# A change to a kernel

A Trainium2 kernel in Tile. Each change is traced through the code before it is run; then its result is given, and at the end why.

## The inputs

From the reference program:

~~~python
D_MODEL = 1024
BATCH = 1
SEQ = 1024
DEPTH = 1
A_HEADS = D_MODEL // 128
A_HEAD_DIM = 64
A_WIDTH = A_HEADS * A_HEAD_DIM
A_PATTERNS = ((128, 1), (512, 4), (2048, 16))
BLK = 128
NEG = -1e30
B_HEADS = D_MODEL // 256
B_EXPAND = 128
B_HEAD_V = 128
B_WIDTH_K = B_HEADS * B_EXPAND
B_WIDTH = B_HEADS * B_HEAD_V
B_CHUNK = 64
FFN_HIDDEN = ((8 * D_MODEL // 3 + 255) // 256) * 256
PLE_DIM = 256
EPS = 1e-6
IN_SIZES = (A_WIDTH, A_WIDTH, A_WIDTH,
            B_WIDTH_K, B_WIDTH_K, B_WIDTH, B_WIDTH,
            D_MODEL, D_MODEL)
IN_TOTAL = sum(IN_SIZES)
IN_SPLITS = [int(s) for s in np.cumsum(IN_SIZES)[:-1]]
kernel_name = "hybrid_dilated_attn_hgrn2_gated_merge"
_first_inputs = setup_inputs
_narrow_inputs = setup_inputs
_drawn_inputs = setup_inputs
def setup_inputs(seed: int = 0) -> dict:
    key = jax.random.key(seed)
    ks = jax.random.split(key, 20)
    nrm = lambda k, shape, fan_in: jax.random.normal(k, shape, jnp.float32) * (fan_in ** -0.5)
    gain = lambda k, shape: 1.0 + 0.01 * jax.random.normal(k, shape, jnp.float32)
    return {
        "x": jax.random.normal(ks[0], (BATCH, SEQ, D_MODEL), jnp.float32),
        "p": jax.random.normal(ks[1], (DEPTH, BATCH, SEQ, PLE_DIM), jnp.float32),
        "norm_mix": gain(ks[2], (DEPTH, D_MODEL)),
        "w_in": nrm(ks[3], (DEPTH, D_MODEL, IN_TOTAL), D_MODEL),
        "hg_lb": 0.1 * jax.random.normal(ks[4], (DEPTH + 1, B_WIDTH_K), jnp.float32),
        "hg_norm": gain(ks[5], (DEPTH, B_HEAD_V)),
        "w_a_up": nrm(ks[6], (DEPTH, A_WIDTH, D_MODEL), A_WIDTH),
        "w_b_up": nrm(ks[7], (DEPTH, B_WIDTH, D_MODEL), B_WIDTH),
        "w_out": nrm(ks[8], (DEPTH, D_MODEL, D_MODEL), D_MODEL),
        "norm_ffn": gain(ks[9], (DEPTH, D_MODEL)),
        "w_gu": nrm(ks[10], (DEPTH, D_MODEL, 2 * FFN_HIDDEN), D_MODEL),
        "w_down": nrm(ks[11], (DEPTH, FFN_HIDDEN, D_MODEL), FFN_HIDDEN),
        "norm_ple": gain(ks[12], (DEPTH, D_MODEL)),
        "w_pe": nrm(ks[13], (DEPTH, PLE_DIM, D_MODEL), PLE_DIM),
        "w_pg": nrm(ks[14], (DEPTH, D_MODEL, D_MODEL), D_MODEL),
        "norm_final": gain(ks[15], (D_MODEL,)),
    }
def setup_inputs(seed=0):
    import zlib
    import numpy as np
    out = dict(_first_inputs(seed))
    spreads = {}
    factors = {}
    for name, (base, spread) in spreads.items():
        noise = np.random.default_rng([zlib.crc32(name.encode()), seed]).standard_normal(out[name].shape)
        drawn = base * np.exp(spread * noise) if base else spread * noise
        out[name] = __import__('jax').numpy.asarray(drawn.astype(out[name].dtype))
    for name, factor in factors.items():
        out[name] = (out[name] * factor).astype(out[name].dtype)
    return out
def setup_inputs(seed=0):
    out = dict(_narrow_inputs(seed))
    wider = {'norm_mix': 8.82, 'hg_norm': 12.0, 'norm_ffn': 9.75, 'norm_ple': 12.0, 'norm_final': 6.44}
    for name, times in wider.items():
        mean = out[name].mean()
        out[name] = (mean + times * (out[name] - mean)).astype(out[name].dtype)
    return out
def setup_inputs(seed=0):
    import zlib
    import numpy as np
    out = dict(_drawn_inputs(seed))
    spreads = {}
    factors = {'norm_ple': 3.035}
    for name, (base, spread) in spreads.items():
        noise = np.random.default_rng([zlib.crc32(name.encode()), seed]).standard_normal(out[name].shape)
        drawn = base * np.exp(spread * noise) if base else spread * noise
        out[name] = __import__('jax').numpy.asarray(drawn.astype(out[name].dtype))
    for name, factor in factors.items():
        out[name] = (out[name] * factor).astype(out[name].dtype)
    return out
~~~

## The kernel

This version passes the check below. Parts that the changes do not touch are left out, as marked.

~~~python
import math
from collections import deque
from contextlib import ExitStack
from itertools import chain, islice
import numpy as np
import concourse.bass as bass
import concourse.tile as tile
from concourse import mybir
from concourse._compat import with_exitstack
F32 = mybir.dt.float32
F32R = mybir.dt.float32r
U8 = mybir.dt.uint8
AF = mybir.ActivationFunctionType
ALU = mybir.AluOpType
PSUM = bass.MemoryType.PSUM
DRAM = bass.MemoryType.DRAM
P = 128
S = 1024
D = 1024
KD = D // P
NTOK = S // P
AW = 512
NPAIR = 4
HB = 4
FH = 2816
NF = FH // P
ORDER = (1, 5, 7, 2, 3, 4, 6)
DOWN_ORDER = (1, 5, 2, 6, 3, 7, 4)
NH = NF // 2
PARTS = ((0, 4), (4, 4), (8, 3))
WARM = 12
NSTART, NTOGETHER = 4, 3
LEAD, EVERY = (1, 1), (1, 2)
Y_ROW, Y_PV, Y_START = (0.4, 0.9), (0.6, 0.8), 0.5
SCALE_A, SCALE_B = 0.9, (1.6, 1.3, 1.3, 1.3, 1.0)
EPS = 1e-6
LEVELS = (1, 2, 4, 8, 16, 32, 64)
V_MIX, V_FFN, V_PLE, V_FIN, V_LB0, V_LB1, V_HGN = 0, 8, 16, 24, 32, 36, 40
NVEC = 41
class Ring:
    count = 0
    def __init__(self, pool, tags):
        self.pool, self.tags, self.n = pool, list(tags), 0
    def next(self, shape, dtype, name):
        tag = self.tags[self.n % len(self.tags)]
        self.n += 1
        Ring.count += 1
        return self.pool.tile(list(shape), dtype, tag=tag, name=f"{name}_{Ring.count}")
class Then:
    def __init__(self, first, n, rest):
        self.rings = [first] * n + [rest]
    def next(self, *args):
        return (self.rings.pop(0) if len(self.rings) > 1 else self.rings[0]).next(*args)
class Filler:
    def __init__(self):
        self.queue, self.credit = deque(), 0.0
    def add(self, gen):
        self.queue.append(gen)
        return gen
    def step(self):
        gen = self.queue[0]
        try:
            return next(gen)
        except StopIteration:
            self.queue.popleft()
            return 0.0
    def run(self, us):
        self.credit += us
        while self.queue and self.credit > 0:
            self.credit -= self.step()
        if not self.queue:
            self.credit = 0.0
    def finish(self, gen=None):
        while self.queue if gen is None else gen in self.queue:
            self.step()
    def along(self, steps, scale):
        for us in steps:
            self.run(us * scale)
def drain(gen):
    for _ in gen:
        pass
def beside(steps, prep):
    for us in steps:
        next(prep, None)
        yield us
    drain(prep)
@with_exitstack
def block_kernel(ctx: ExitStack, tc: tile.TileContext, a: dict, out: bass.AP):
    nc = tc.nc
    pe, dve, act, pool = nc.tensor, nc.vector, nc.scalar, nc.gpsimd
    cp = ctx.enter_context(tc.tile_pool(name="cp", bufs=1))
    sm = ctx.enter_context(tc.tile_pool(name="sm", bufs=8))
    sb = ctx.enter_context(tc.tile_pool(name="sb", bufs=1))
    ps = ctx.enter_context(tc.tile_pool(name="ps", bufs=1, space=PSUM))
    dr = ctx.enter_context(tc.tile_pool(name="dr", bufs=1, space=DRAM))
    def ring(ids):
        return Ring(sb, [f"s{i}" for i in ids])
    def half_ring(ids):
        return Ring(sb, [f"h{i}" for i in ids])
    def pring(*tags):
        return Ring(ps, tags)
    ident = cp.tile([P, P], F32, name="ident")
    ones = cp.tile([P, P], F32, name="ones")
    lmask = cp.tile([P, len(LEVELS), P // 2], U8, name="lmask")
    vec = cp.tile([P, NVEC], F32, name="vec")
    eps = cp.tile([P, 1], F32, name="eps")
    ones_r = cp.tile([P, P], F32R, name="ones_r")
    dve.memset(ones, 1.0)
    act.copy(ones_r, ones)
    dve.memset(eps, EPS)
    def f32(t):
        return t.bitcast(F32)
    RAW, HI, LO = ring(range(0, 3)), ring(range(3, 6)), ring([8, 6, 7])
    def weight(src, shape, hi_ring=None, lo_ring=None):
        raw = RAW.next(shape, F32, "wr")
        nc.sync.dma_start(raw, src)
        hi = (hi_ring or HI).next(shape, F32R, "wh")
        lo = (lo_ring or LO).next(shape, F32R, "wl")
        pool.tensor_scalar(hi, raw, 1.0, 0.0, ALU.mult, ALU.add)
        dve.tensor_sub(lo, raw, f32(hi))
        return hi, lo
    def weight_parts(src, shape):
        raw, hi, lo = RAW.next(shape, F32, "wr"), HI.next(shape, F32R, "wh"), LO.next(shape, F32R, "wl")
        def part(j):
            ks = slice(4 * j, 4 * j + 4)
            nc.sync.dma_start(raw[:, ks], src[:, ks])
            pool.tensor_scalar(hi[:, ks], raw[:, ks], 1.0, 0.0, ALU.mult, ALU.add)
            dve.tensor_sub(lo[:, ks], raw[:, ks], f32(hi)[:, ks])
        return (hi, lo), part
    def gemm_steps(dst, w, x, c0, n, ks, first=True, last=True):
        hi, lo = w
        for k in ks:
            xh, xl = x[k]
            pe.matmul(dst, hi[:, k, :], xh[:, c0 : c0 + n], start=first and k == ks[0], stop=False)
            pe.matmul(dst, hi[:, k, :], xl[:, c0 : c0 + n], start=False, stop=False)
            pe.matmul(dst, lo[:, k, :], xh[:, c0 : c0 + n], start=False, stop=last and k == ks[-1])
            yield 3 * 0.214 * n / 512
    def gemm(*args, **kw):
        drain(gemm_steps(*args, **kw))
    def newton(y, acc, tmp):
        dve.tensor_mul(tmp, y, y)
        dve.scalar_tensor_tensor(tmp, tmp, -0.5, acc, op0=ALU.mult, op1=ALU.mult)
        return dve.scalar_tensor_tensor(y, tmp, 1.5, y, op0=ALU.add, op1=ALU.mult)
    def rstd_rep(dst, sq, bank, inv, t1, t2, first=True):
        pe.matmul(bank, ones, sq, start=first, stop=True)
        act.activation(dst, bank, AF.Abs_reciprocal_sqrt, bias=eps, scale=inv)
        read = act.activation(t1, bank, AF.Identity, bias=eps, scale=inv)
        return read, newton(dst, t1, t2)
    def split(src, hr, lr):
        h, l = hr.next([P, S], F32R, "h"), lr.next([P, S], F32R, "l")
        act.copy(h, src)
        dve.tensor_sub(l, src, f32(h))
        return h, l
    def split_gain(src, gcol, hi, lo):
        act.activation(hi, src, AF.Identity, scale=vec[:, gcol : gcol + 1])
        dve.scalar_tensor_tensor(lo, src, vec[:, gcol : gcol + 1], f32(hi), op0=ALU.mult, op1=ALU.subtract)
    halves = c0, c1 = slice(0, 512), slice(512, 1024)
    def block(slots, src, eng=dve):
        t = slots.next([P, 2, 512], F32R, "B")
        act.copy(t[:, 0], src)
        eng.tensor_sub(t[:, 1], src, f32(t)[:, 0])
        return t[:, 0], t[:, 1]
    def right_b11(f, i, n, slots):
        return block(slots, f[i][:, c0])
    def right_t1(f, i, n, slots, eng=dve):
        dve.tensor_sub(f[i][:, c0], f[i][:, c1], f[i][:, c0])
        return block(slots, f[i][:, c0], eng)
    def right_t3(f, i, n, slots, eng=dve):
        pool.tensor_sub(f[i][:, c1], f[i + n][:, c1], f[i][:, c1])
        return block(slots, f[i][:, c1], eng)
    def right_b21(f, i, n, slots):
        return block(slots, f[i + n][:, c0])
    def right_b22(f, i, n, slots):
        return block(slots, f[i + n][:, c1])
    def right_t4(f, i, n, slots, t2=None, eng=dve):
        if t2 is None:
            t2 = f[i + n][:, c1]
            pool.tensor_sub(t2, t2, f[i][:, c0])
        dve.tensor_sub(f[i + n][:, c0], f[i + n][:, c0], t2)
        return block(slots, f[i + n][:, c0], eng)
    def right_t2(f, i, n, slots, t2=None, eng=dve):
        return block(slots, f[i + n][:, c1] if t2 is None else t2, eng)
    RIGHT = {1: right_b11, 5: right_t1, 7: right_t3, 2: right_b21, 3: right_b22, 4: right_t4, 6: right_t2}
    def product_part(dst, q, right, more, first, last):
        for k, (bh, bl) in enumerate(right):
            end = last and k == len(right) - 1
            pe.matmul(dst, q[:, 0, k], bh, start=first and not more and k == 0, stop=False, skip_group_check=more)
            pe.matmul(dst, q[:, 0, k], bl, start=False, stop=False, skip_group_check=more)
            pe.matmul(dst, q[:, 1, k], bh, start=False, stop=end, skip_group_check=more)
    def winograd(units, qr, sr, after=()):
        def lefts():
            for src0, src1, n in units:
                w0, w1 = RAW.next([P, 2 * n, P], F32, "w0"), RAW.next([P, 2 * n, P], F32, "w1")
                nc.sync.dma_start(w0, src0)
                nc.sync.dma_start(w1, src1)
                a11, a12, a21, a22 = w0[:, :n], w0[:, n:], w1[:, :n], w1[:, n:]
                s12, s34 = sr.next([P, 2, n, P], F32, "s12"), sr.next([P, 2, n, P], F32, "s34")
                s1, s2, s3, s4 = s12[:, 0], s12[:, 1], s34[:, 0], s34[:, 1]
                pool.tensor_add(s1, a21, a22)
                pool.tensor_sub(s3, a11, a21)
                pool.tensor_sub(s2, s1, a11)
                pool.tensor_sub(s4, a12, s2)
                left = {1: a11, 2: a12, 3: s4, 4: a22, 5: s1, 6: s2, 7: s3}
                for m in ORDER:
                    q = qr.next([P, 2, n, P], F32R, "q")
                    act.copy(q[:, 0], left[m])
                    dve.tensor_sub(q[:, 1], left[m], f32(q)[:, 0])
                    yield q
        left_gen, ahead, unit_gen = chain(lefts(), after), [], iter(enumerate(units))
        banks = (pring("b0", "b1", "b2", "ov"), pring("pt0", "pt1", "sp"))
        def lead():
            ahead.extend(islice(left_gen, len(qr.tags) - len(ahead)))
        def next_left():
            lead()
            return ahead.pop(0)
        def product(dst, n, right, more):
            product_part(dst, next_left(), right[:n], more, True, True)
        def unit(right, tr):
            i, (_, _, n) = next(unit_gen)
            if i % 2 == 0:
                b1, b2, b3, b4 = (banks[0].next([P, 512], F32, "u") for _ in range(4))
            else:
                b1, b2 = (banks[1].next([P, 512], F32, "u") for _ in range(2))
                b34 = banks[1].next([P, 2, 512], F32, "u")
                b3, b4 = b34[:, 0], b34[:, 1]
            m, v = tr.next([P, 2, 512], F32, "m"), tr.next([P, 2, 512], F32, "v")
            bank = {1: b1, 2: b1, 3: b4, 4: b3, 5: b4, 6: b2, 7: b3}
            kept = {1: m[:, 0], 5: m[:, 1]}
            m57, u = v[:, 0], v[:, 1]
            for j in ORDER:
                product(bank[j], n, right[j], j in (2, 3, 4))
                if j in kept:
                    act.copy(kept[j], bank[j])
                if j == 7:
                    dve.tensor_add(m57, b3, kept[5])
                if j == 6:
                    dve.tensor_add(u, b2, kept[1])
                yield j, {2: b1, 3: b4, 4: b3, 7: m57, 6: u}.get(j)
        return unit, next_left, lead
    H = ring(range(9, 25))
    SQ = ring([47])
    MS = pring("pt0")
    TMP = ring([37, 38])
    EV = half_ring([0, 1, 2])
    sg_dram = dr.tile([16, P, S], F32, name="sg_dram")
    def gate_row(j):
        return (j % 2) * 8 + j // 2
    XR, SQT = ring(range(25, 33)), ring([39, 40])
# ... lines 249 to 251 left out
    scratch = cp.tile([P, 1], F32, name="scratch")
    act.activation(scratch, eps, AF.Square)
    warm = MS.next([P, 512], F32, "warm")
    for _ in range(WARM):
        pe.matmul(warm[:, :P], ones, ones, start=True, stop=True)
    w_start = [weight_parts(a["w_in"][20 + t], [P, KD, P]) for t in range(NTOGETHER)]
    both = ps.tile([P, 2, 512], F32, tag="sp", name="start")
    banks = [ps.tile([P, 512], F32, tag=t, name=f"start_{t}") for t in ("b0", "b1", "b2", "ov")]
    banks = [banks[:2], banks[2:], [both[:, 0], both[:, 1]]]
    TB = {5: (33, 34, 35, 36), 7: (41, 42, 43, 44), 4: (25, 26, 27, 45), 6: (32, 29, 30, 48)}
    right = {j: [None] * 4 for j in TB}
    def start_rights(j, i):
        for k in {5: (i,), 7: (i + 4,)}.get(j, ()):
            act.activation(xr8[k], xr8[k], AF.Identity, scale=vec[:, V_MIX + k : V_MIX + k + 1])
        right[j][i] = RIGHT[j](xr8, i, 4, ring([TB[j][i]]))
    def latest(engine):
        return next(i for i in reversed(nc.cur_bb.bb.instructions) if i.engine == engine)
    for k in range(KD):
        xr = XR.next([P, S], F32, "xr")
        h, l = H.next([P, S], F32R, "xh"), H.next([P, S], F32R, "xl")
        for c, cs in enumerate(halves if k == 0 else [slice(0, S)]):
            nc.sync.dma_start(xr[:, cs], a["xT"][k][:, cs])
            if k == 0:
# ... lines 275 to 279 left out
            split_gain(xr[:, cs], V_MIX + k, h[:, cs], l[:, cs])
        xg.append((h, l))
        xr8.append(xr)
        if k == 0:
            w_start[2][1](0)
# ... lines 285 to 292 left out
        for ((hi, lo), _), bs in zip(w_start, banks):
            for b, cs in zip(bs, halves):
                pe.matmul(b, hi[:, k, :], h[:, cs], start=k == 0, stop=False)
                pe.matmul(b, hi[:, k, :], l[:, cs], start=False, stop=False)
                pe.matmul(b, lo[:, k, :], h[:, cs], start=False, stop=k == KD - 1)
        if k == 6:
            nc.sync.dma_start(ident, a["ident"])
# ... lines 300 to 302 left out
    rs = ring([46]).next([P, S], F32, "rs")
    t1, t2 = TMP.next([P, S], F32, "t"), TMP.next([P, S], F32, "t")
    for c in range(2):
        cs = slice(c * 512, c * 512 + 512)
        scale_read, _ = rstd_rep(rs[:, cs], sqs[:, cs], MS.next([P, 512], F32, "ms"), 1.0 / D, t1[:, cs], t2[:, cs])
    with tc.issue_after(last_sum.ins):
        w_next = weight(a["w_in"][20 + NTOGETHER], [P, KD, P], ring([45]), ring([48]))
# ... lines 310 to 313 left out
    banks.append([ps.tile([P, 512], F32, tag=t, name=f"start_{t}") for t in ("pt1", "pt0")])
    for b, cs in zip(banks[-1], halves):
        gemm(b, w_next, xg, cs.start, 512, range(KD))
    GT = ring([37, 38, 39])
    for t, bs in enumerate(banks):
        ev = GT.next([P, S], F32, "gt")
        for c, cs in enumerate(halves):
            emptied = dve.tensor_mul(ev[:, cs], bs[c], rs[:, cs])
            first_emptied = emptied if t < 2 else first_emptied
        nc.sync.dma_start(sg_dram[gate_row(t)], ev)
    MM = pring("b0", "b1", "b2", "sp", "ov")
    QK, VR, PT = ring(range(25, 34)), ring([39, 37, 38, 40, 36, 2, 5, 7]), ring([45, 48])
    PR = (ring([34, 35]), ring(range(41, 45)))
    OT = half_ring([3])
    ya_dram = dr.tile([NPAIR, P, S], F32, name="ya_dram")
    yb_dram = dr.tile([HB, P, S], F32, name="yb_dram")
    qk_dram = dr.tile([2 * NPAIR, P, S], F32, name="qk_dram")
    hg_dram = {n: dr.tile([HB, P, S], F32, name=f"hg{n}_dram") for n in "fkqg"}
    def proj_chunk(dst, w, c):
        cs = slice(c * 512, c * 512 + 512)
        b = MM.next([P, 512], F32, "mm")
        yield from gemm_steps(b, w, xg, c * 512, 512, range(KD))
        dve.tensor_mul(dst, b, rs[:, cs])
    def qk_parts(p, h, res):
# ... lines 338 to 341 left out
        for cs in halves:
            raw = EV.next([P, 512], F32, "qr")
            for o in both:
                nc.sync.dma_start(raw[o], qk_dram[2 * p][rows, cs])
            yield
            act.copy(q[:, cs], raw)
            act.copy(kh[:, cs], f32(kl)[:, cs])
            yield
            dve.tensor_sub(q[64:, cs], raw[64:], f32(q)[64:, cs])
            dve.tensor_sub(kl[:, cs], f32(kl)[:, cs], f32(kh)[:, cs])
            yield
    def nat_gemm(b, wts, t):
        ts_ = slice(t * P, (t + 1) * P)
        for k in range(KD):
            hi, lo = wts[k // 4]
            xh, xl = xg[k]
            pe.matmul(b, xh[:, ts_], hi[:, k % 4, :], start=(k == 0), stop=False)
            pe.matmul(b, xh[:, ts_], lo[:, k % 4, :], start=False, stop=False)
            pe.matmul(b, xl[:, ts_], hi[:, k % 4, :], start=False, stop=(k == KD - 1))
            yield 3 * 0.107
    def v_gemm(half, vs):
        wts = [weight(a["w_v"][half, j], [P, 4, 256]) for j in range(2)]
        for t in range(NTOK):
            if t % 2 == 0:
                vs.append(VR.next([P, 2, 4, 2, 64], F32R, "v"))
            v = vs[-1]
            b = MM.next([P, 512], F32, "mm")[:, :256]
# ... lines 369 to 374 left out
            )
    def gate_gemm(j, w=None):
        w = w or weight(a["w_in"][20 + j], [P, KD, P])
        for c in range(2):
            ev = EV.next([P, 512], F32, "gt")
            yield from proj_chunk(ev, w, c)
            nc.sync.dma_start(sg_dram[gate_row(j)][:, c * 512 : c * 512 + 512], ev)
    SEG = {1: (256,), 2: (256,), 3: (384,), 4: (512,), 5: (512, 256), 6: (512, 256), 7: (512, 384), 8: (512, 512)}
    def attend_rows(g, qkh, rows):
        q, kh, kl = qkh
        pr2 = None
        for i in range(4 * g, 4 * g + 4):
            n = (i + 1) * P
            sp = ps.tile([P, S], F32, tag="sp", name=f"sp{Ring.count}")
# ... lines 389 to 401 left out
            m = sm.tile([P, 1], F32, tag="m", name="m")
            den = sm.tile([P, 1], F32, tag="den", name="den")
            rd = sm.tile([P, 1], F32, tag="rd", name="rd")
# ... lines 405 to 413 left out
    def attend_values(p, h, g, rows, vs):
        hh = (2 * p + h) % 4
        s_, o_ = slice(64 * h, 64 * h + 64), slice(64 - 64 * h, 128 - 64 * h)
        ov = ps.tile([P, 512], F32, tag="ov", name=f"ov{p}{h}{g}")
        nj = 4 * g + 4
        def pv(j, c0, pth):
            lv = vs[j // 2][:, j % 2, hh].rearrange("p a d -> p (a d)")
            pe.matmul(ov[:, c0:], lv, pth[:, 0, c0:], start=(j == 0), stop=False)
            pe.matmul(ov[:, c0:], lv, pth[:, 1, c0:], start=False, stop=(j == nj - 1))
        behind = None
        for j in range(nj):
            i0 = max(0, j - 4 * g)
            pt = ps.tile([P, 512], F32, tag=f"pt{j % 2}", name=f"pt{p}{h}{g}{j}")
# ... lines 427 to 442 left out
    def together(values, rows, lead, every):
        yield from islice(rows, lead)
        for n, us in enumerate(values):
            yield us
            if n % every == every - 1:
                yield from islice(rows, 1)
        yield from rows
    HP = pring("sp", "pt0", "pt1", "ov")
    VN = ring([39, 37, 38, 40])
    FR, QR, GR, KR = ring([25, 29]), ring([26, 30]), ring([27, 28]), ring([33, 34])
    GS, AR = ring([31, 32]), ring([41, 7])
    QD, KN, ST = ring([42, 43]), ring([44]), ring([45])
    N1, N2, N3 = ring([48]), ring([47]), ring([36])
    def ib_gemm(half, vn):
        wts = [weight(a["w_ib"][half, j], [P, 4, 256]) for j in range(2)]
        vn += [VN.next([P, 4, 256], F32, "vn") for _ in range(2)]
        for t in range(NTOK):
            b = MM.next([P, 512], F32, "mm")[:, :256]
            yield from nat_gemm(b, wts, t)
            act.activation(vn[t // 4][:, t % 4, :], b, AF.Identity, scale=rn[:, t : t + 1])
    def hg_parts(hd):
        res = {n: r.next([P, S], F32, n) for n, r in (("f", FR), ("k", KR), ("q", QR), ("g", GR))}
        for n, t in res.items():
            nc.sync.dma_start(t, hg_dram[n][hd])
        return res
# ... lines 468 to 482 left out
    def double(hl, res):
        view = lambda t: t.rearrange("p (n two h) -> p n two h", two=2, h=hl)
        whole = res["whole"][hl].rearrange("p (n two) -> p n two", two=2)
        kv, qv = view(res["k"]), view(res["qd"])
        eng = pool if hl == LEVELS[-1] else dve
        for t, half in ((kv, 0), (qv, 1)):
            by = whole[:, :, 1 - half : 2 - half]
            eng.tensor_mul(t[:, :, half, :], t[:, :, half, :], by if hl == 1 else by.to_broadcast([P, S // (2 * hl), hl]))
# ... lines 491 to 549 left out
        t1, t2 = N1.next([P, S], F32, "t1"), N2.next([P, S], F32, "t2")
# ... lines 551 to 568 left out
    lb, oml = cp.tile([P, HB], F32, name="lb"), cp.tile([P, HB], F32, name="oml")
    e0, e1 = cp.tile([P, HB], F32, name="e0"), cp.tile([P, HB], F32, name="e1")
# ... lines 571 to 580 left out
    right[1], right[2], right[3] = (
        [(h[:, cs], l[:, cs]) for h, l in xg[k0 : k0 + 4]] for k0, cs in ((0, c0), (4, c0), (4, c1))
    )
    for j in range(NTOGETHER + 1, NSTART):
        drain(gate_gemm(j))
    units = [(j, j + 1) for j in range(0, 20, 2)]
    proj_unit, _, proj_lead = winograd([(a["w_in"][i], a["w_in"][j], 4) for i, j in units], ring(range(3, 8)), Then(ring([40, 47]), 2, ring([28, 31])))
    with tc.issue_after(first_emptied.ins), tc.issue_after(scale_read.ins):
        proj_lead()
# ... lines 590 to 595 left out
    TG, EO = ring([37, 38, 39]), ring([40, 47, 8])
    def proj_dst(j):
        if j < 8:
            return qk_dram[j]
        return hg_dram["fg"[j % 2]][j // 2 - 4] if j < 16 else hg_dram["q"][j - 16]
    rn = cp.tile([P, NTOK], F32, name="rn")
    for tiles in units:
        done = dict(proj_unit(right, TG))
        e0, e1 = (EO.next([P, S], F32, "pj") for _ in range(2))
        dve.tensor_add(e0[:, c1], done[3], done[6])
        dve.tensor_add(e1[:, c0], done[4], done[6])
        pool.tensor_add(e1[:, c1], done[7], done[6])
        if tiles[0] < 8:
            dve.scalar_tensor_tensor(e0[:, c0], done[2], -0.125, rs[:, c0], op0=ALU.mult, op1=ALU.mult)
            dve.scalar_tensor_tensor(e0[:, c1], e0[:, c1], -0.125, rs[:, c1], op0=ALU.mult, op1=ALU.mult)
        else:
            dve.tensor_mul(e0[:, c0], done[2], rs[:, c0])
            dve.tensor_mul(e0[:, c1], e0[:, c1], rs[:, c1])
        pool.tensor_mul(e1, e1, rs)
        if 8 <= tiles[0] < 16:
            hd = tiles[0] // 2 - 4
            k = EO.next([P, S], F32, "k")
            act.activation(e0, e0, AF.Sigmoid)
            pool.tensor_scalar(e0, e0, oml[:, hd : hd + 1], lb[:, hd : hd + 1], ALU.mult, ALU.add)
            pool.tensor_scalar(k, e0, -1.0, 1.0, ALU.mult, ALU.add)
            nc.sync.dma_start(hg_dram["k"][hd], k)
            for cs in halves:
# ... lines 623 to 632 left out
    MA, YA = ring(range(17, 25)), ring(range(9, 17))
    ya, ma = [], []
    def gates_a(d0):
        for d in range(d0, d0 + 4):
            ma.append(MA.next([P, S], F32, "ma"))
            nc.sync.dma_start(ma[d], sg_dram[d])
        for m in ma[d0:]:
            act.activation(m, m, AF.Sigmoid)
    def ya_parts():
        for j in range(NPAIR):
            yr = RAW.next([P, S], F32, "yr")
            nc.sync.dma_start(yr, ya_dram[j])
            ya.append(split(yr, YA, YA))
        yield 0.0
    def merge_a(d):
        w = weight(a["w_up"][d][:, :4], [P, 4, P])
        if d % 4 == 0:
            gates_a(d)
        m = ma[d]
        for c, cs in enumerate(halves):
            b = MM.next([P, 512], F32, "mm")
            yield from gemm_steps(b, w, ya, c * 512, 512, range(4))
            dve.tensor_mul(m[:, cs], b, m[:, cs])
    fill = Filler()
    gates = iter(range(NSTART, 16))
    def add_gates(n=None):
        for j in islice(gates, n):
            fill.add(gate_gemm(j))
# ... lines 661 to 663 left out
    MM = pring("b0", "b1", "b2")
    NB = ring([47]).next([P, S], F32, "nb")
    nc.sync.dma_start(NB, a["nb"])
    drain(v_gemm(0, vs[0]))
    RAW, HI, LO = ring([0, 1]), ring([3, 4]), ring([8, 6])
# ... lines 669 to 672 left out
    groups = [(p, h, g) for p in range(NPAIR) for h in range(2) for g in range(2)]
    for (p, h, g), after in zip(groups, groups[1:] + [None]):
        if (p, h, g) == (2, 0, 0):
            fill.finish(v_last)
# ... lines 677 to 679 left out
        prep = iter(())
        if p + 1 < NPAIR and g == 1:
            prep = qk_parts(p + 1, h, qk)
        if p == 3 and (h, g) == (1, 0):
            hg = [hg_parts(0)]
        if p == 3 and (h, g) == (1, 1):
            prep = hg_start(hg[0])
        next_rows, ahead = [], iter(())
        if after:
            p1, h1, g1 = after
            ahead = attend_rows(g1, qk[p1, h1], next_rows)
        values = attend_values(p, h, g, rows, vs[p // 2])
        fill.along(beside(together(values, ahead, LEAD[g], EVERY[g]), prep), SCALE_A)
        rows = next_rows
    fill.finish(ib_last)
    RAW, HI, LO = ring([0, 1, 2]), ring([3, 4, 5]), ring([8, 6])
    def overlapped(hd):
        front = chain(hg_start(hg[hd]) if hd else (), hg_scores(hg[hd])) if hd < HB else iter(())
        if hd:
            for us in hg_output(hd - 1, vn[(hd - 1) // 2], **hg[hd - 1]):
                yield us
                yield from islice(front, 1)
        if hd + 1 < HB:
            hg.append(hg_parts(hd + 1))
        yield from front
    add_gates()
# ... lines 706 to 713 left out
    MM = pring("b0", "b1", "b2", "sp", "pt0", "pt1", "ov")
    def mm():
        return MM.next([P, 512], F32, "mm")
    LO = ring([8, 6, 7])
    YB, SG, MH = ring([27, 33, 37, 39, 31, 32, 43, 44]), ring([35, 36, 34, 40]), ring(range(9, 25))
    yb, mx, later = [], [], []
    def split_half(src, hl, cs):
        act.copy(hl[0][:, cs], src[:, cs])
        dve.tensor_sub(hl[1][:, cs], src[:, cs], f32(hl[0])[:, cs])
    for j in range(HB):
        yr = RAW.next([P, S], F32, "yr")
        nc.sync.dma_start(yr, yb_dram[j])
        yb.append(split(yr, YB, YB))
    for d in range(KD):
        w = weight(a["w_up"][d][:, 4:], [P, 4, P])
# ... lines 729 to 732 left out
        for cs in halves:
            b = mm()
            gemm(b, w, yb, cs.start, 512, range(4))
            dve.tensor_mul(sb_[:, cs], b, sb_[:, cs])
            (dve if d > 4 else pool).tensor_add(sb_[:, cs], sb_[:, cs], ma[d][:, cs])
            later.append((sb_, hl, cs))
            if len(later) > 1:
                split_half(*later.pop(0))
        mx.append(hl)
    split_half(*later.pop())
    x1_dram = dr.tile([KD, P, S], F32, name="x1_dram")
    act_dram = dr.tile([NF, P, S], F32, name="act_dram")
    def pair(r, name):
        return [r.next([P, 512], F32, name) for _ in range(2)]
    def square(d, c, x, sums, sq_ring, eng):
        if d == 0:
            act.activation(sums[c], x, AF.Square)
        else:
            sq = sq_ring.next([P, 512], F32, "sq")
            act.activation(sq, x, AF.Square)
            eng.tensor_add(sums[c], sums[c], sq)
    def token_scale(rs, sums, tmps):
        for c in range(2):
            rstd_rep(rs[c], sums[c], mm(), 1.0 / D, tmps[0], tmps[1])
    RS = dict(zip(ORDER, [list(range(j, j + 4)) for j in (35, 39, 43, 9, 13, 17, 21)]))
    SUMS, RS2 = half_ring([0, 1]), half_ring([2, 3])
    XS, XG = ring([25, 26]), ring(range(27, 35))
    SLOTS = {j: ring(r) for j, r in RS.items()}
    sums = pair(SUMS, "sums")
    xs, right = [None] * KD, {j: [] for j in ORDER}
    for d in (0, 4, 1, 5, 2, 6, 3, 7):
        x = XS.next([P, S], F32, "x1")
        nc.sync.dma_start(x, a["xT"][d])
        w = weight(a["w_out"][d], [P, KD, P])
        bs = [mm(), mm()]
        if d == 0:
            for b, cs in zip(bs, halves):
                gemm(b, w, mx, cs.start, 512, range(KD - 1), last=False)
        for b, cs in zip(bs, halves):
            gemm(b, w, mx, cs.start, 512, range(KD - 1 if d == 0 else 0, KD), first=d > 0)
            dve.tensor_add(x[:, cs], b, x[:, cs])
        nc.sync.dma_start(x1_dram[d], x)
        g = XG.next([P, S], F32, "xg")
        xs[d] = g
        for c, cs in enumerate(halves):
            act.activation(g[:, cs], x[:, cs], AF.Identity, scale=vec[:, V_FFN + d : V_FFN + d + 1])
        for j in ORDER[:2] if d < 4 else ORDER[2:3]:
            right[j].append(RIGHT[j](xs, d % 4, 4, SLOTS[j]))
        if d >= 4:
            f = xs[d - 4]
            pool.tensor_sub(f[:, c0], g[:, c1], f[:, c0])
        for c, cs in enumerate(halves):
            square(d, c, x[:, cs], sums, RS2, pool)
    for j in ORDER[3:]:
        t2 = [(xs[i][:, c0],) if j in (4, 6) else () for i in range(4)]
        right[j] = [RIGHT[j](xs, i, 4, SLOTS[j], *t2[i]) for i in range(4)]
    first_dram = dr.tile([NH, P, 2, 512], F32, name="first_dram")
    second_dram = dr.tile([NH, P, 2, 512], F32, name="second_dram")
    t_dram = {j: dr.tile([NH, P, 512], F32, name=f"t{j}_dram") for j in (5, 7, 4, 6)}
    down_src = {1: first_dram[:, :, 0], 2: second_dram[:, :, 0], 3: second_dram[:, :, 1]}
    down_src.update({j: t for j, t in t_dram.items()})
    S_SLOTS = [ring([i]) for i in range(16, 22)]
    def down_lefts():
        need = {1: ((0, 0),), 5: ((1, 0), (1, 1)), 2: ((0, 1),), 6: ((0, 0),), 3: ((0, 1),), 7: ((0, 0), (1, 0)), 4: ((1, 1),)}
        sums = {}
        for j in DOWN_ORDER:
            for d in range(4):
                for p, (k0, n) in enumerate(PARTS):
                    raw = RAW.next([P, 2, n, P], F32, "w")
                    for i, (row, half) in enumerate(need[j]):
                        nc.sync.dma_start(raw[:, i], a[f"w_dn{p}"][d + 4 * row, half])
                    x, src = raw[:, 0], raw[:, 0]
                    if j == 5:
                        if p == 0:
                            sums[d, 0] = S_SLOTS[d].next([P, 2, n, P], F32, "s")
                        if p == 2 and d % 2 == 0:
                            sums[d, 2] = S_SLOTS[4 + d // 2].next([P, 2, n, P], F32, "s")
                    if j in (5, 6, 3):
                        src = sums[d - d % 2, 2][:, d % 2] if p == 2 else sums[d, 0][:, p]
                        if j == 5:
                            dve.tensor_add(src, x, raw[:, 1])
                        elif j == 6:
                            dve.tensor_sub(src, src, x)
                        else:
                            dve.tensor_sub(src, x, src)
                    if j == 7:
                        dve.tensor_sub(src, x, raw[:, 1])
                    q = QR.next([P, 2, n, P], F32R, "q")
                    act.copy(q[:, 0], src)
                    dve.tensor_sub(q[:, 1], src, f32(q)[:, 0])
                    yield q
    T, QR = ring([29, 30, 31, 34, 8]), ring(range(3, 8))
    ffn_unit, next_left, _ = winograd(
        [(a["w_gu"][2 * ft], a["w_gu"][2 * ft + 1], 4) for ft in range(NF)], QR, ring([47, 48]), down_lefts()
    )
    BT, TT, TH = ring([25, 26]), ring([27]), half_ring([0, 1])
    DOWN_SLOTS = ring([28, 32, 33] + RS[1] + RS[5]), ring(RS[7] + RS[2] + RS[3][:3])
    STAGE = ring([26, 27])
    def down_rights(n, right):
        for i0 in range(0, NH, 2):
            m = min(2, NH - i0)
            t = STAGE.next([P, 2, 512], F32, "st")
            nc.sync.dma_start(t[:, :m], down_src[DOWN_ORDER[n]][i0 : i0 + m].rearrange("i p t -> p i t"))
            for i in range(m):
                right.append(block(DOWN_SLOTS[n % 2], t[:, i]))
                yield
    rs, down_right = None, {n: [] for n in range(len(DOWN_ORDER))}
    for ft in range(NF):
        done = {}
        if ft == NF - 1:
            ahead = down_rights(0, down_right[0])
        for j, r in ffn_unit(right, T):
            done[j] = r
            if ft == NF - 1:
                for _ in islice(ahead, {1: 6, 5: 5}.get(j, 0)):
                    pass
            if j == 2 and rs is not None:
                gs = T.next([P, S], F32, "gs")
                dve.tensor_mul(gs[:, c0], r, rs[0])
                act.activation(gs[:, c0], gs[:, c0], AF.Silu)
        if rs is None:
            rs = pair(RS2, "rs")
            t = ring([33]).next([P, 2, 512], F32, "t")
            token_scale(rs, sums, [t[:, 0], t[:, 1]])
            gs = T.next([P, S], F32, "gs")
            dve.tensor_mul(gs[:, c0], done[2], rs[0])
            act.activation(gs[:, c0], gs[:, c0], AF.Silu)
        us = T.next([P, S], F32, "us")
        if ft >= NH:
            bt = BT.next([P, 2, 512], F32, "bt")
            nc.sync.dma_start(bt[:, 0], first_dram[ft - NH, :, 1])
            nc.sync.dma_start(bt[:, 1], t_dram[5][ft - NH])
        dve.tensor_add(gs[:, c1], done[3], done[6])
        dve.tensor_mul(gs[:, c1], gs[:, c1], rs[1])
        act.activation(gs[:, c1], gs[:, c1], AF.Silu)
        dve.tensor_add(us[:, c0], done[4], done[6])
        pool.tensor_add(us[:, c1], done[7], done[6])
        dve.tensor_mul(us[:, c0], us[:, c0], gs[:, c0])
        dve.tensor_mul(us[:, c1], us[:, c1], gs[:, c1])
        halves_of = us.rearrange("p (c t) -> p c t", c=2)
        if ft < NH:
            t1 = TH.next([P, 512], F32, "t1")
            nc.sync.dma_start(first_dram[ft], halves_of)
            dve.tensor_sub(t1, us[:, c1], us[:, c0])
            nc.sync.dma_start(t_dram[5][ft], t1)
        else:
            i = ft - NH
            nc.sync.dma_start(second_dram[i], halves_of)
            t23, t4 = TT.next([P, 2, 512], F32, "t23"), TH.next([P, 512], F32, "t4")
            dve.tensor_sub(t23[:, 0], us[:, c1], bt[:, 1])
            dve.tensor_sub(t4, us[:, c0], t23[:, 0])
            pool.tensor_sub(t23[:, 1], us[:, c1], bt[:, 0])
            nc.sync.dma_start(t_dram[6][i], t23[:, 0])
            nc.sync.dma_start(t_dram[4][i], t4)
            nc.sync.dma_start(t_dram[7][i], t23[:, 1])
    XA, KEEP, OUT = ring([29, 30, 31, 34, 16, 17, 18, 19]), [ring([22, 23]), ring([24, 25])], ring([8, 48])
    xa, sums, x3 = {}, pair(SUMS, "sums"), {}
    SQ2 = ring([47])
    X3 = ring(RS[7] + RS[2] + [13, 14, 15, 20, 21, 24, 25, 26])
    def bank_set(n):
        if n == 0:
            return [ps.tile([P, 512], F32, tag=t, name=f"dn{t}{Ring.count}") for t in ("b0", "b1", "b2", "ov")]
        two = ps.tile([P, 2, 512], F32, tag="sp", name=f"dnsp{Ring.count}")
        one = [ps.tile([P, 512], F32, tag=t, name=f"dn{t}{Ring.count}") for t in ("pt0", "pt1")]
        return [*one, two[:, 0], two[:, 1]]
    def kept_tiles(r, name):
        pairs = [r.next([P, 2, 512], F32, name) for _ in range(2)]
        return [pairs[d // 2][:, d % 2] for d in range(4)]
    def residual(i):
        xa[i] = XA.next([P, S], F32, "xa")
        nc.sync.dma_start(xa[i], x1_dram[i])
        return xa[i]
    def next_norm(i, c):
        if i not in x3:
            x3[i] = X3.next([P, S], F32R, "xh"), X3.next([P, S], F32R, "xl")
        x, cs = xa[i][:, halves[c]], halves[c]
        split_gain(x, V_PLE + i, x3[i][0][:, cs], x3[i][1][:, cs])
        square(i, c, x, sums, SQ2, pool)
    def down_result(j, d, b):
        if j == 1:
            act.copy(u[d], b)
        if j == 5:
            act.copy(m57[d], b)
        if j == 2:
            t = OUT.next([P, 512], F32, "t")
# ... lines 918 to 922 left out
        if j == 3:
            t = OUT.next([P, 512], F32, "t")
            dve.tensor_add(t, b, u[d])
            dve.tensor_mul(t, t, rs[1])
            dve.tensor_add(xa[d][:, c1], xa[d][:, c1], t)
        if j == 7:
            t, x = OUT.next([P, 512], F32, "t"), residual(d + 4)
            dve.tensor_add(m57[d], b, m57[d])
            dve.tensor_add(t, m57[d], u[d])
            dve.tensor_mul(t, t, rs[1])
            dve.tensor_add(x[:, c1], x[:, c1], t)
            dve.tensor_mul(u[d], u[d], rs[0])
            pool.tensor_add(x[:, c0], x[:, c0], u[d])
        if j == 4:
            t, x = OUT.next([P, 512], F32, "t"), xa[d + 4]
# ... lines 938 to 940 left out
    banks = {}
    for n, j in enumerate(DOWN_ORDER):
        if j in (1, 5, 6, 7):
            banks[j] = bank_set(1 if j == 5 else 0)
        b, more = banks[{2: 1, 3: 5, 4: 7}.get(j, j)], j in (2, 3, 4)
        ahead = down_rights(n + 1, down_right[n + 1]) if n + 1 < len(DOWN_ORDER) else iter(())
        for d in range(4):
            for p, (k0, m) in enumerate(PARTS):
                product_part(b[d], next_left(), down_right[n][k0 : k0 + m], more, p == 0, p == len(PARTS) - 1)
            down_result(j, d, b[d])
# ... lines 951 to 959 left out
    PX, PW = ring([41, 23, 47, 48]), ring([38, 42, 28, 7])
    WH, WL = ring([3, 4, 33, 35]), ring([5, 6, 36, 37])
    RF, T4 = ring([27, 22]), ring([8, 32, 39, 40])
    px = []
    for k in range(2):
        pr = RAW.next([P, S], F32, "pr")
        nc.sync.dma_start(pr, a["pT"][k])
        px.append(split(pr, PX, PX))
    wpe = [weight(a["w_pe"][j], [P, 2, 512], PW, PW) for j in range(2)]
    rs = None
    sumf, rf = RF.next([P, S], F32, "sumf"), RF.next([P, S], F32, "rf")
    def ple(d, w, c0, n):
        nonlocal rs
        cs = slice(c0, c0 + n)
        b = mm()[:, :n]
        gemm(b, w, x3, c0, n, range(KD))
        if rs is None:
            rs = pair(RS2, "rs3")
            token_scale(rs, sums, [T4.next([P, 512], F32, "t") for _ in range(2)])
        hi, lo = wpe[d // 4]
        o = (d % 4) * P
# ... lines 981 to 984 left out
        act.activation(t, t, AF.Sigmoid)
        if d == KD - 1 and c0 + n == S:
            act.activation(scratch, t[:, :1], AF.Abs_reciprocal_sqrt)
            g, t = t, T4.next([P, 512], F32, "t")[:, :n]
        else:
            g = t
        dve.tensor_mul(t, b2, g)
        x = xa[d][:, cs]
        dve.tensor_add(x, x, t)
        if d == 0:
            act.activation(sumf[:, cs], x, AF.Square)
        else:
            if d == KD - 1 and c0 + n == S:
                dve.tensor_mul(t, x, x)
            else:
                act.activation(t, x, AF.Square)
            if d < KD - 1:
                pool.tensor_add(sumf[:, cs], sumf[:, cs], t)
        act.activation(x, x, AF.Identity, scale=vec[:, V_FIN + d : V_FIN + d + 1])
        return t
    OS = ring([25, 26])
    later = []
    def finish(c0, n, t, last):
        cs = slice(c0, c0 + n)
        t1, t2 = (T4.next([P, 512], F32, "t")[:, :n] for _ in range(2))
        b = mm()[:, :n]
        pe.matmul(b, ones, sumf[:, cs], start=True, stop=False)
        rstd_rep(rf[:, cs], t, b, 1.0 / D, t1, t2, first=False)
        if last:
            for j in range(2):
                o = OS.next([P, 4, n], F32, "o")
                for d in range(4):
                    (pool if d == 3 else dve).tensor_mul(o[:, d, :], xa[4 * j + d][:, cs], rf[:, cs])
                nc.sync.dma_start(out[4 * j : 4 * j + 4, :, cs].rearrange("d p t -> p d t"), o)
            return
        def scaled(d):
            x = xa[d][:, cs]
            (pool if d % 2 else dve).tensor_mul(x, x, rf[:, cs])
            nc.sync.dma_start(out[d][:, cs], x)
        later.extend((scaled, d) for d in range(KD))
    for d in range(4):
        w = weight(a["w_pg"][d], [P, KD, P], WH, WL)
        for cs in halves:
# ... lines 1028 to 1030 left out
    for c0, n in ((0, 512), (512, 256), (768, 256)):
# ... lines 1032 to 1048 left out
        right = np.arange(P).reshape(-1, 2, h)[:, 1].reshape(1, -1)
        lm.append((s // (2 * h) == right // (2 * h)) & (s % (2 * h) < h))
    lm = np.stack(lm, 1)
    return nb, lm.astype(np.float32), np.eye(P, dtype=np.float32)
def _tiles(w):
    k, n = w.shape
    return np.ascontiguousarray(w.reshape(k // P, P, n // P, P).transpose(2, 1, 0, 3))
def _strips(w):
    return np.ascontiguousarray(w.reshape(2, 4, P, 2, 256).transpose(3, 0, 2, 1, 4))
# ... lines 1058 to 1064 left out
    gu = _tiles(i["w_gu"][0]).reshape(2, NF, P, KD, P).transpose(1, 0, 2, 3, 4).reshape(2 * NF, P, KD, P)
# ... lines 1066 to 1087 left out
def kernel(**inputs):
# ... lines 1089 to 1092 left out
    args = {
        k: nc.dram_tensor(k, v.shape, mybir.dt.from_np(v.dtype), kind="ExternalInput").ap() for k, v in arrays.items()
    }
    o = nc.dram_tensor("outT", (KD, P, S), F32, kind="ExternalOutput").ap()
# ... lines 1097 to 1102 left out
~~~

## The check

Each version is built for the chip and then run in the instruction-level simulator with its race detector on. The run must end, and the outputs must be finite and agree with the reference within bounds. A version can fail by a data race, a semaphore race, a deadlock, NaN or inf, wrong values, a read of memory that it has not written, or a refusal by the build. The simulator fills memory that was never written with NaN and refuses most reads of bytes that still belong to an earlier tile. Tile gives a tile its slot at its first write; tiles of one tag take their slots in the order in which the code first writes them, while other ready work may be reordered; a deadlock over slots is found when the kernel is built.

## Change 1, to the kernel above

~~~diff
--- before.py
+++ after.py
@@ -187,12 +187,21 @@
             pe.matmul(dst, q[:, 0, k], bh, start=first and not more and k == 0, stop=False, skip_group_check=more)
             pe.matmul(dst, q[:, 0, k], bl, start=False, stop=False, skip_group_check=more)
             pe.matmul(dst, q[:, 1, k], bh, start=False, stop=end, skip_group_check=more)
-    def winograd(units, qr, sr, after=()):
+    def winograd(units, qr, sr, after=(), early=False):
         def lefts():
-            for src0, src1, n in units:
-                w0, w1 = RAW.next([P, 2 * n, P], F32, "w0"), RAW.next([P, 2 * n, P], F32, "w1")
-                nc.sync.dma_start(w0, src0)
-                nc.sync.dma_start(w1, src1)
+            def load(src, n, name):
+                w = RAW.next([P, 2 * n, P], F32, name)
+                nc.sync.dma_start(w, src)
+                return w
+            def split_left(x, n):
+                q = qr.next([P, 2, n, P], F32R, "q")
+                act.copy(q[:, 0], x)
+                dve.tensor_sub(q[:, 1], x, f32(q)[:, 0])
+                return q
+            second = None
+            for i, (src0, src1, n) in enumerate(units):
+                w0 = second if early and i == 1 else load(src0, n, "w0")
+                w1 = load(src1, n, "w1")
                 a11, a12, a21, a22 = w0[:, :n], w0[:, n:], w1[:, :n], w1[:, n:]
                 s12, s34 = sr.next([P, 2, n, P], F32, "s12"), sr.next([P, 2, n, P], F32, "s34")
                 s1, s2, s3, s4 = s12[:, 0], s12[:, 1], s34[:, 0], s34[:, 1]
@@ -201,11 +210,11 @@
                 pool.tensor_sub(s2, s1, a11)
                 pool.tensor_sub(s4, a12, s2)
                 left = {1: a11, 2: a12, 3: s4, 4: a22, 5: s1, 6: s2, 7: s3}
-                for m in ORDER:
-                    q = qr.next([P, 2, n, P], F32R, "q")
-                    act.copy(q[:, 0], left[m])
-                    dve.tensor_sub(q[:, 1], left[m], f32(q)[:, 0])
-                    yield q
+                for m in ORDER[1:] if early and i == 1 else ORDER:
+                    yield split_left(left[m], n)
+                    if early and i == 0 and m == ORDER[1]:
+                        second = load(units[1][0], n, "w0")
+                        yield split_left(second[:, :n], n)
         left_gen, ahead, unit_gen = chain(lefts(), after), [], iter(enumerate(units))
         banks = (pring("b0", "b1", "b2", "ov"), pring("pt0", "pt1", "sp"))
         def lead():
@@ -760,7 +769,7 @@
     SLOTS = {j: ring(r) for j, r in RS.items()}
     sums = pair(SUMS, "sums")
     xs, right = [None] * KD, {j: [] for j in ORDER}
-    for d in (0, 4, 1, 5, 2, 6, 3, 7):
+    for d in range(KD):
         x = XS.next([P, S], F32, "x1")
         nc.sync.dma_start(x, a["xT"][d])
         w = weight(a["w_out"][d], [P, KD, P])
@@ -776,16 +785,14 @@
         xs[d] = g
         for c, cs in enumerate(halves):
             act.activation(g[:, cs], x[:, cs], AF.Identity, scale=vec[:, V_FFN + d : V_FFN + d + 1])
-        for j in ORDER[:2] if d < 4 else ORDER[2:3]:
-            right[j].append(RIGHT[j](xs, d % 4, 4, SLOTS[j]))
         if d >= 4:
-            f = xs[d - 4]
-            pool.tensor_sub(f[:, c0], g[:, c1], f[:, c0])
+            t2 = xs[d - 4][:, c0]
+            pool.tensor_sub(t2, g[:, c1], t2)
+        for j in (1, 5) if d < 4 else (7, 2, 3, 6, 4):
+            sums_there = (t2,) if j in (4, 6) else ()
+            right[j].append(RIGHT[j](xs, d % 4, 4, SLOTS[j], *sums_there))
         for c, cs in enumerate(halves):
-            square(d, c, x[:, cs], sums, RS2, pool)
-    for j in ORDER[3:]:
-        t2 = [(xs[i][:, c0],) if j in (4, 6) else () for i in range(4)]
-        right[j] = [RIGHT[j](xs, i, 4, SLOTS[j], *t2[i]) for i in range(4)]
+            square(d, c, x[:, cs], sums, RS2, dve)
     first_dram = dr.tile([NH, P, 2, 512], F32, name="first_dram")
     second_dram = dr.tile([NH, P, 2, 512], F32, name="second_dram")
     t_dram = {j: dr.tile([NH, P, 512], F32, name=f"t{j}_dram") for j in (5, 7, 4, 6)}
@@ -823,7 +830,7 @@
                     yield q
     T, QR = ring([29, 30, 31, 34, 8]), ring(range(3, 8))
     ffn_unit, next_left, _ = winograd(
-        [(a["w_gu"][2 * ft], a["w_gu"][2 * ft + 1], 4) for ft in range(NF)], QR, ring([47, 48]), down_lefts()
+        [(a["w_gu"][2 * ft], a["w_gu"][2 * ft + 1], 4) for ft in range(NF)], QR, ring([47, 48]), down_lefts(), early=True
     )
     BT, TT, TH = ring([25, 26]), ring([27]), half_ring([0, 1])
     DOWN_SLOTS = ring([28, 32, 33] + RS[1] + RS[5]), ring(RS[7] + RS[2] + RS[3][:3])
@@ -836,12 +843,15 @@
             for i in range(m):
                 right.append(block(DOWN_SLOTS[n % 2], t[:, i]))
                 yield
+    g0, g1 = ffn_unit(right, T), ffn_unit(right, T)
+    begun = [next(g0), next(g0)], [next(g1)]
+    first_units = [chain(begun[0], g0), chain(begun[1], g1)]
     rs, down_right = None, {n: [] for n in range(len(DOWN_ORDER))}
     for ft in range(NF):
         done = {}
         if ft == NF - 1:
             ahead = down_rights(0, down_right[0])
-        for j, r in ffn_unit(right, T):
+        for j, r in first_units.pop(0) if first_units else ffn_unit(right, T):
             done[j] = r
             if ft == NF - 1:
                 for _ in islice(ahead, {1: 6, 5: 5}.get(j, 0)):
~~~

### Trace

1. The hunks, in order.
 - `winograd` gains `early=False`. `lefts()` gets the helpers `load` (RAW ring) and `split_left` (the `qr` ring). With `early`, unit 1's `w0` is loaded and its left 1 is yielded after unit 0's left 5.
 - The w_out loop order changes from (0,4,1,5,...) to 0..7.
 - The right factors 2, 3, 6, 4 move inside that loop for d >= 4. They use SLOTS tags s9..s24.
 - `square` gets `dve` instead of `pool` for the accumulation.
 - The ffn call passes `early=True`; the projection call keeps False.
 - Before the ft loop, g0 is advanced twice and g1 once. Unit 1 therefore takes tags from T (s31, s34) and from banks[1] (pt0, pt1, sp) early. The loop consumes `first_units`.

2. Are lefts and products still in the same order? ORDER = (1,5,7,2,3,4,6). Yields: u0.1, u0.5, u1.1, u0.7, u0.2, u0.3, u0.4, u0.6, then u1.5, u1.7 and so on. Consumption: `next(g0)` twice takes u0.1 and u0.5, and `next(g1)` takes u1.1. The rest of g0 takes 7,2,3,4,6, then g1 takes 5 onward. They match. `unit_gen` is advanced at the first `next` of each generator, so g0 has i=0 and g1 has i=1. From unit 2 on, the order is the plain one. For the projection with `early` False, every unit loads w0 then w1, as before.

3. RAW is `ring([0, 1, 2])` at this point. Unit 0's w0 and w1 and unit 1's `second` occupy three different tags. Unit 1's w1 comes back to the tag of unit 0's w0, whose reads (left 1, left 2, s2..s4) were all issued earlier in code. `ahead` holds up to five q tiles from QR s3..s7, each popped before the next refill. The s12/s34 pair of unit 1 is requested only after unit 0's left 6 is split. Nothing circular here.

4. The right factors, for d=4, i=0. At d=0, `right_t1` left T1 = b12 - b11 in xs[0][c0], after right 1 had copied b11. At d=4, `t2 = xs[0][:, c0]` becomes b22 - T1. Factor 7 writes xs[0][c1] = b22 - b12 from untouched b22. Factor 2 copies b21, factor 3 copies b22, factor 6 copies T2, and factor 4 sets xs[4][c0] = b21 - T2 after factor 2 read it. d=7 works the same with xs[3] and xs[7]. The arithmetic agrees with the old order.

5. Do the moved rights wait on mixer tiles? `MH` is `ring(range(9,25))`, and SLOTS[2] starts at s9, which holds an `mx` half read by the gemms up to d=7. At d=4 the block in s9 must wait for the d=7 gemm. That gemm needs weights (s0..s8), mx and free mm banks, and those are emptied through x in s25/s26. The x tiles are read by the gain activation, the store and `square`. XG has eight tags, so no g tile waits for a right. Nothing in that chain needs right[2][0], so later ready work can pass it. Order-dependent delay, but no data cycle in the printed lines.

6. `square` on `dve` adds into `sums[c]` in SBUF halves with legal fp32 operands. d=0 is still the first in the loop, so `sums` is initialised before its first add.

7. PSUM. Unit 0 holds b0 (b1 of the code), b1 (b2), b2 (b3), ov (b4). Unit 1's first product writes `bank[1]` = b1, tag pt0. When is this pt0 tile released? Its readers are `act.copy(kept[1], b1)`, then the accumulating product j=2 writes it, then for ft=1 `dve.tensor_mul(gs[:, c0], r, rs[0])` reads it with r = b1. So the last reader needs `rs[0]`.

8. Where does `rs` come from? At the end of ft=0, `if rs is None:` calls `token_scale(rs, sums, ...)`, which runs `rstd_rep(rs[c], sums[c], mm(), ...)` for c=0,1. The tag of `mm()` has to be counted. `MM = pring("b0","b1","b2","sp","pt0","pt1","ov")` starts at 0. The w_up loop takes 8 x 2 = 16, and the w_out loop takes `bs = [mm(), mm()]`, 8 x 2 = 16, a total of 32. 32 mod 7 = 4 is pt0 and 33 mod 7 = 5 is pt1. Before the change, unit 1 had not begun there, so pt0 and pt1 were free.

9. Lines 729 to 732 in the w_up loop are left out and could hold another `mm()`. Does that rescue the count? The passing kernel already calls token_scale while done[2] (tag b0), done[4] (b2) and done[3] (ov) are unread, with done[2] needing `rs[0]`. Two consecutive ring tags that avoid b0, b2 and ov are only (sp, pt0) or (pt0, pt1). A pair with b0 for c=0 would close a cycle through done[2]; b2 and ov wait likewise, since `us[:, c0]` and `gs[:, c1]` lead to products with rs-scaled tiles, and ov's add could in principle run early. With the printed count the pair is (pt0, pt1), and pt0 occurs in both safe pairs.

10. A correction to the force of step 9: done[3] and done[4] are read by adds that do not themselves need rs, so b2 or ov might be released through reordering. The finding therefore rests on the printed count of 32, which gives pt0 directly.

11. Follow c=0 through. `next(g1)` issued unit 1's product 1 before the loop, so pt0's order of first writes is unit 1's b1, then token_scale's bank. The `pool.tile` has bufs=1. `pe.matmul(bank, ones, sq, ...)` waits for b1's release. That release waits for `dve.tensor_mul(gs[:, c0], b1, rs[0])` of ft=1. `rs[0]` is written by `act.activation(dst, bank, ...)` and newton, after that matmul. The cycle: bank in pt0, then rs[0], then the reader of unit 1's b1, then pt0. Reordering cannot help, because first writes within a tag keep code order and the rest are true data dependences.

12. T tiles: m,v of unit 0 in s29, s30 and of unit 1 in s31, s34; gs takes s8, us takes s29 after m's reads at j=6. The ft=1 gs takes s30 after v's m57 and u are read at the end of ft=0. No second cycle.

13. Weighing. The order of lefts, the right-factor algebra and the SBUF rings hold. The early start of unit 1 takes pt0 before the norm scale gets its bank there, and unit 1's tile can be drained only with that scale. This is a certain slot cycle on every schedule, found at build, before any value is computed. The forecast is a deadlock.

Verdict before the run: it deadlocks (chance of passing: 4 in 100).

### Result

The version deadlocked.

~~~text
DeadlockException: Deadlock detected!
Tile w0_1055_8046 (needed by I-8047, InstDMACopy from kernel.py::194) is waiting for a slot of tag 's0' of pool 'sb' (bufs=1); all of that tag's slots are held by w1_1017_7769.
Tile mm_1009_7706 (needed by I-7707, InstMatmult from kernel.py::145) is waiting for a slot of tag 'pt0' of pool 'ps' (bufs=1); all of that tag's slots are held by u_992_7597.
Tile w1_1056_8048 (needed by I-8049, InstDMACopy from kernel.py::194) is waiting for a slot of tag 's1' of pool 'sb' (bufs=1); all of that tag's slots are held by w0_1036_7907.
Tile q_1033_7859 (needed by I-7860, InstTensorCopy from kernel.py::198) is waiting for a slot of tag 's6' of pool 'sb' (bufs=1); all of that tag's slots are held by q_1015_7751.
Tile q_1034_7875 (needed by I-7876, InstTensorCopy from kernel.py::198) is waiting for a slot of tag 's7' of pool 'sb' (bufs=1); all of that tag's slots are held by q_1020_7777.
Tile u_993_7598 (needed by I-7828, InstMatmult from kernel.py::187) is waiting for a slot of tag 'pt1' of pool 'ps' (bufs=1); all of that tag's slots are held by mm_1010_7713.
Tile u_1027_7853 (needed by I-7862, InstMatmult from kernel.py::187) is waiting for a slot of tag 'b0' of pool 'ps' (bufs=1); all of that tag's slots are held by u_975_7535.
Tile m_1031_7857 (needed by I-7890, InstTensorCopy from kernel.py::242) is waiting for a slot of tag 's34' of pool 'sb' (bufs=1); all of that tag's slots are held by v_996_7601.
Tile w0_1075_8186 (needed by I-8187, InstDMACopy from kernel.py::194) is waiting for a slot of tag 's2' of pool 'sb' (bufs=1); all of that tag's slots are held by w1_1037_7909.
Tile s34_1039_7912 (needed by I-7914, InstTensorTensor from kernel.py::209) is waiting for a slot of tag 's48' of pool 'sb' (bufs=1); all of that tag's slots are held by s34_1019_7772.
Tile q_1042_7935 (needed by I-7936, InstTensorCopy from kernel.py::198) is waiting for a slot of tag 's5' of pool 'sb' (bufs=1); all of that tag's slots are held by q_1024_7825.
[cut]
~~~

## Trying a fix

Steps 8 and 11 found it. `mm_1009_7706` is the c=0 bank of `token_scale`, waiting for 'pt0', held by `u_992_7597`, unit 1's first bank, whose last reader needs `rs[0]`. `u_993_7598` waits for 'pt1' behind `mm_1010_7713`, the c=1 bank. The scale must be computed before `next(g1)`.

~~~diff
--- before.py
+++ after.py
@@ -845,7 +845,11 @@
                 yield
     g0, g1 = ffn_unit(right, T), ffn_unit(right, T)
-    begun = [next(g0), next(g0)], [next(g1)]
+    begun = [[next(g0), next(g0)]]
+    rs = pair(RS2, "rs")
+    t = ring([33]).next([P, 2, 512], F32, "t")
+    token_scale(rs, sums, [t[:, 0], t[:, 1]])
+    begun.append([next(g1)])
     first_units = [chain(begun[0], g0), chain(begun[1], g1)]
-    rs, down_right = None, {n: [] for n in range(len(DOWN_ORDER))}
+    down_right = {n: [] for n in range(len(DOWN_ORDER))}
     for ft in range(NF):
         done = {}
@@ -857,15 +861,8 @@
                 for _ in islice(ahead, {1: 6, 5: 5}.get(j, 0)):
                     pass
-            if j == 2 and rs is not None:
+            if j == 2:
                 gs = T.next([P, S], F32, "gs")
                 dve.tensor_mul(gs[:, c0], r, rs[0])
                 act.activation(gs[:, c0], gs[:, c0], AF.Silu)
-        if rs is None:
-            rs = pair(RS2, "rs")
-            t = ring([33]).next([P, 2, 512], F32, "t")
-            token_scale(rs, sums, [t[:, 0], t[:, 1]])
-            gs = T.next([P, S], F32, "gs")
-            dve.tensor_mul(gs[:, c0], done[2], rs[0])
-            act.activation(gs[:, c0], gs[:, c0], AF.Silu)
         us = T.next([P, S], F32, "us")
         if ft >= NH:
~~~

Both scale banks are now first written before unit 1's `u` tiles, and their readers need only `sums`, `eps` and s33, whose `xg` readers all come earlier in the code. Unit 0's `gs` moves to j=2 but keeps s8, and `us` keeps s29, so the T order and the MM count stay. The remaining risk is a second fault behind this one, in the early lefts or the moved right factors; the rings recounted show none. Chance of passing: 87 in 100.

The patched version passed the check.

The run confirms that computing the scale before `next(g1)` ends the deadlock, and no second fault showed; it was not run on a chip. The patch cures the fault. It adds one order to change 1: unit 1's first product now waits until the scale has read `pt0`. "must be computed before `next(g1)`" is too strong: a bank in tag `b1` at the old place is open too. "need only" omits the `RS2` tiles that the readers write.

## Why change 1 failed

The rule that decides is one slot per tag: with bufs=1 a PSUM tile is first written in code order and freed only after every reader. The pool's declaration and the stated check supply the one slot and the code order of first writes. In the passing kernel unit 1 began only after `token_scale`, so the scale's banks took `pt0` and `pt1` first and waited for nothing of unit 1.

On a chip. The build stops while the instructions are being ordered, so no program exists and nothing reaches a chip.

The trace in hindsight. Steps 7, 8 and 11 decided it, and they hold. Step 8's count rested on a w_up loop with left-out lines; the message confirmed its tag. Step 9's closing argument about `b2` and `ov` was a guess, withdrawn in step 10. Step 5's doubt about the moved rights on s9 to s24 is now answered: the patched version keeps rights 2, 3, 6 and 4 inside the loop and `square` on `dve`, and it passed, so neither brings a fault under this check.

To carry over. When a generator is advanced early so that it claims tags sooner, list every allocation between that point and its old start, and check that none lands on a claimed tag whose release needs, directly or through other tiles, that allocation's own result.
